# A change to a kernel

A Trainium2 kernel in raw Bass. Each change is traced through the code before it is run; then its result is given, and at the end why.

## The inputs

From the reference program:

~~~python
D_MODEL = 1024
BATCH = 1
SEQ = 512
DEPTH = 2
N_MIXERS = 2
HEAD_DIM = 64
N_HEADS = D_MODEL // HEAD_DIM
N_KV_HEADS = N_HEADS // 4
GROUP = N_HEADS // N_KV_HEADS
Q_DIM = N_HEADS * HEAD_DIM
KV_DIM = N_KV_HEADS * HEAD_DIM
QKV_DIM = Q_DIM + 2 * KV_DIM
WINDOW = 128
BLOCK = 128
ROT_DIM = HEAD_DIM // 4
ROPE_THETA = 500000.0
CONV_CH = D_MODEL
CONV_WIDTH = 31
D_FF = 2816
FFN_RES_WEIGHT = 0.5
NORM_EPS = 1e-6
LN_EPS = 1e-5
N_ATTN_LAYERS = (DEPTH + 1) // 2
N_CONV_LAYERS = DEPTH // 2
kernel_name = "hybrid_swa_sink_conformer_conv_macaron"
_drawn_inputs = setup_inputs
def setup_inputs(seed: int = 0) -> dict:
    key = jax.random.key(seed)
    ks = jax.random.split(key, 20)
    def nrm(k, shape, scale):
        return jax.random.normal(k, shape, jnp.float32) * scale
    na, nc = N_ATTN_LAYERS, N_CONV_LAYERS
    return {
        "x": nrm(ks[0], (BATCH, SEQ, D_MODEL), 1.0),
        "norm_pre": 1.0 + nrm(ks[1], (DEPTH, 3, D_MODEL), 0.05),
        "norm_post": 1.0 + nrm(ks[2], (DEPTH, 3, D_MODEL), 0.05),
        "w_ffn_in": nrm(ks[3], (DEPTH, 2, D_MODEL, 2 * D_FF), D_MODEL ** -0.5),
        "w_ffn_out": nrm(ks[4], (DEPTH, 2, D_FF, D_MODEL), D_FF ** -0.5),
        "attn_w_qkv": nrm(ks[5], (na, D_MODEL, QKV_DIM), D_MODEL ** -0.5),
        "attn_b_qkv": nrm(ks[6], (na, QKV_DIM), 0.02),
        "attn_w_o": nrm(ks[7], (na, Q_DIM, D_MODEL), Q_DIM ** -0.5),
        "attn_b_o": nrm(ks[8], (na, D_MODEL), 0.02),
        "attn_sinks": nrm(ks[9], (na, N_HEADS), 0.5),
        "conv_w_pw1": nrm(ks[10], (nc, D_MODEL, 2 * CONV_CH), D_MODEL ** -0.5),
        "conv_b_pw1": nrm(ks[11], (nc, 2 * CONV_CH), 0.02),
        "conv_w_dw": nrm(ks[12], (nc, CONV_WIDTH, CONV_CH), CONV_WIDTH ** -0.5),
        "conv_b_dw": nrm(ks[13], (nc, CONV_CH), 0.02),
        "conv_ln_g": 1.0 + nrm(ks[14], (nc, CONV_CH), 0.05),
        "conv_ln_b": nrm(ks[15], (nc, CONV_CH), 0.02),
        "conv_w_pw2": nrm(ks[16], (nc, CONV_CH, D_MODEL), CONV_CH ** -0.5),
        "conv_b_pw2": nrm(ks[17], (nc, D_MODEL), 0.02),
    }
def setup_inputs(seed=0):
    import zlib
    import numpy as np
    out = dict(_drawn_inputs(seed))
    spreads = {}
    factors = {'attn_sinks': 3.917, 'conv_b_pw1': 4.851, 'conv_ln_b': 5.182, 'conv_b_pw2': 3.273}
    for name, (base, spread) in spreads.items():
        noise = np.random.default_rng([zlib.crc32(name.encode()), seed]).standard_normal(out[name].shape)
        drawn = base * np.exp(spread * noise) if base else spread * noise
        out[name] = __import__('jax').numpy.asarray(drawn.astype(out[name].dtype))
    for name, factor in factors.items():
        out[name] = (out[name] * factor).astype(out[name].dtype)
    return out
~~~

## The kernel

This version passes the check below. Parts that the changes do not touch are left out, as marked.

~~~python
from contextlib import ExitStack
import numpy as np
import concourse.bass as bass
from concourse import mybir
F32 = mybir.dt.float32
F32R = mybir.dt.float32r
BF16 = mybir.dt.bfloat16
ALU = mybir.AluOpType
ACT = mybir.ActivationFunctionType
AX = mybir.AxisListType
P = 128
D = 1024
T = 512
KD = D // P
# ... lines 15 to 17 left out
HEADS, KV, HD = 16, 4, 64
GROUP = HEADS // KV
ROT, THETA = HD // 4, 500000.0
NB = T // P
CW = 31
RING = 4
BLK = 8
SLOT = BLK * P
EPS, LN_EPS = 1e-6, 1e-5
PH = 4
# ... lines 28 to 33 stand in the diff
NAT = 2
CONVS = KD - NAT
EARLY = 4
SUBS = 6
HALF_WEIGHT = (0, 2, 3, 5)
FFN_SLOTS = 2 * KF + KD * len(FFN_GROUPS)
QKV_SLOTS, DOWN_SLOTS, PW1_SLOTS = 12, KD, 2 * KD
FFN0 = 0
QKV = FFN0 + FFN_SLOTS
# ... lines 43 to 50 left out
for _name, _n in (("pre", SUBS * KD), ("post", SUBS * KD), ("b_qk", 10), ("b_o", KD), ("b_pw1", 2 * KD),
                  ("ln_g", KD), ("ln_b", KD), ("b_pw2", KD),
# ... lines 53 to 55 left out
N_COLS = _at
# ... lines 57 to 59 left out
def build_program(nc, stream, xT, cols_in, rope_c, rope_s, ident_in, ident_b_in, mask_in, mats_in, conv_in,
                  u_dram, z_dram, outT):
    ctx = ExitStack()
    with ctx:
        def sb(name, shape, dt=F32):
            return ctx.enter_context(nc.sbuf_tensor(name, shape, dt))
        def sem(name):
            return ctx.enter_context(nc.semaphore(name))
# ... lines 68 to 76 left out
        sq = sb("sq_tmp", [P, 2, T])
        r_pre = sb("r_pre", [P, T])
        cols = sb("cols", [P, N_COLS])
        rc, rs = sb("rope_cos", [P, T]), sb("rope_sin", [P, T])
# ... lines 81 to 84 left out
        qT = sb("qT", [P, KD, T])
        kT = sb("kT", [P, 2, T])
# ... lines 87 to 96 left out
        u = [Vf[:, i * T:(i + 1) * T] for i in range(2)]
        al = a_lo[:, :, :].bitcast(F32).rearrange("p a n -> p (a n)")
        ug = al[:, 0:2 * GROUPS * (PAD + NT)].rearrange("p (i g n) -> p i g n", i=2, g=GROUPS)
        conv_c = sb("conv_consts", [P, P + CONVS * GROUPS + NAT * (CW + 1) + P + PH - 1])
        same_q, b_dw = conv_c[:, 0:P], conv_c[:, P:P + CONVS * GROUPS]
        at = P + CONVS * GROUPS
        w_nat = [[conv_c[:, at + c * CW + i:at + c * CW + i + 1] for i in range(CW)] for c in range(NAT)]
        at += NAT * CW
        b_nat = [conv_c[:, at + c:at + c + 1] for c in range(NAT)]
        at += NAT
        phase = [conv_c[:, at + PH - 1 - q:at + PH - 1 - q + P] for q in range(PH)]
# ... lines 108 to 114 stand in the diff
        kf = kT[:, :, :].rearrange("p a n -> p (a n)")
        zg = [z.rearrange("p (g n) -> p g n", g=GROUPS) for z in
              (kf[:, 0:T], kf[:, T:2 * T], rc[:, :], rs[:, :], U[:, 1, :], G[:, 1, :])]
        zsq_sum, *zsq = [z.rearrange("p (g n) -> p g n", g=GROUPS) for z in (G[:, 0, :], U[:, 0, :], ss[:, :])]
        m0, dl, var = sb("mean_early", [P, NT]), sb("mean_rest", [P, NT]), sb("var", [P, NT])
        dl_sq, std = m0, var
        early = sq[:, 0, :].rearrange("p (j n) -> p j n", j=EARLY)
        y = qT
        yv = y[:, :, :].rearrange("p a n -> p (a n)")
        u_nat = [yv[:, NAT * T + c * (CW - 1 + T):NAT * T + (c + 1) * (CW - 1 + T)] for c in range(NAT)]
        nat_acc = [y[:, KD - NAT + c, :] for c in range(NAT)]
        nat_sq, nat_sum = nat_acc, sq[:, 1, :]
        first_raw = qT[:, :, :].rearrange("p a n -> p (a n)").rearrange("p (s n) -> p s n", s=RING)
        warm = U[:, 0, :].bitcast(BF16)
        bank = [ctx.enter_context(nc.psum_tensor(f"bank{i}", [P, T], F32)) for i in range(6)]
        pair = ctx.enter_context(nc.psum_tensor("bank67", [P, 2, T], F32))
        bank += [pair[:, 0, :], pair[:, 1, :]]
        STAT, BCAST, BCAST_B = bank[4], bank[5], bank[0]
        FIRST_BANKS = 6, 7, 2, 3
        A_BANKS, B_BANKS = (6, 7), (0, 1)
        WO_BANKS = 4, 5
        A_LAST, B_LAST, BCAST_LAST = (6, 7, 0), (1, 2, 3), bank[0]
        OUT_BANKS = 6, 7, 1, 2
        PE_OUT, PE_FULL = len(OUT_BANKS), 2
        gains = [G[:, :, :].rearrange("p a n -> p (a n)")[:, k * P:(k + 1) * P] for k in range(PE_OUT)]
        last_sq = sq[:, 1, :], sq[:, 0, :], U[:, 0, :]
        def keys(n):
            return 2 * P if n else P
# ... lines 143 to 157 left out
        s_evac = sem("slot_evacuated")
# ... lines 159 to 164 left out
        s_bc, s_rpre = sem("rms_broadcast"), sem("r_pre_ready")
# ... lines 166 to 174 left out
        s_mats = [sem(f"tap_matrix_loaded{i}") for i in range(MATS)]
# ... lines 176 to 180 left out
        s_cv, s_zg = sem("group_convolved"), sem("z_groups_ready")
# ... lines 182 to 184 left out
        s_m0mm, s_m0, s_zc = sem("early_mean_summed"), sem("early_mean_ready"), sem("z_centred")
# ... lines 186 to 193 left out
        HALVES = slice(0, T // 2), slice(T // 2, T)
        def col(name, i):
            return cols[:, COLS[name] + i:COLS[name] + i + 1]
        def blk(ring, s, k, width=P):
            return ring[:, s, k * width:(k + 1) * width]
        block = ctx.enter_context(nc.Block())
        @block.sync
        def _(sp):
            PRE = SUBS * KD
            sp.dma_start(cols[:, 0:PRE], cols_in[:, 0:PRE]).then_inc(s_pre, 16)
            for k in range(KD):
                at = slice(k * P, (k + 1) * P)
                sp.dma_start(h[:, k, :], xT[at, :]).then_inc(s_h0[k], 16)
                sp.dma_start(first_raw[:, :, at], stream[0:RING, :, at].rearrange("s p n -> p s n")
                             ).then_inc(s_raw0[k], 16)
                if k == 2:
                    sp.dma_start(cols[:, PRE:], cols_in[:, PRE:]).then_inc(s_cols, 16)
            for s in range(RING):
                sp.dma_start(raw[:, s, :], stream[RING + s, :, :]).then_inc(s_raw[s], 16)
            def load(n, s):
                sp.wait_ge(s_lo, n + (1 - RING))
                sp.dma_start(raw[:, s, :], stream[bass.ds(n, 1), :, :].rearrange("a p n -> p (a n)")
                             ).then_inc(s_raw[s], 16)
            def loads(turn0, turn1):
                with sp.Fori(turn0, turn1) as i:
                    for s in range(RING):
                        load(RING * i + s, s)
# ... lines 221 to 237 stand in the diff
                sp.dma_start(by_groups(z_dram, i), zg[i]).then_inc(s_zd[i % 4], 16)
            def load_y(i):
                sp.wait_ge(s_zd[i % 4], 16 * (i // 4 + 1))
                sp.dma_start(y[:, NAT + i, :], z_dram[i, :, :]).then_inc(s_y[NAT + i], 16)
            conv_turn = (PW1 + 2 * RING) // RING
            loads(2, conv_turn)
            for j in range(KD):
                n = PW1 + 2 * RING + 2 * j
# ... lines 246 to 249 left out
                if j == 0:
                    sp.wait_ge(s_root, 3 * 4 + 1)
                    load_matrices(0)
                if j >= NAT:
                    store_u(j - NAT)
                    load_groups(j - NAT)
            load_matrices(CONVS - 1)
            for i in range(EARLY):
                store_z(i)
            sp.wait_ge(s_nat, NAT)
            for i in range(EARLY):
                load_y(i)
            store_z(4)
            sp.wait_ge(s_sqmm, 1)
# ... lines 264 to 267 left out
            def store(done, first, m, tok):
                sp.wait_ge(done, (SUBS - 1) * KD + m - first + 1)
                sp.dma_start(outT[m * P:(m + 1) * P, tok], h[:, m, tok]).then_inc(s_out, 16)
# ... lines 271 to 274 left out
            sp.wait_ge(s_out, 16 * (KD - PE_FULL + KD - PE_OUT + PE_OUT))
        @block.gpsimd
        def _(pool):
# ... lines 278 to 282 left out
            def swap(c, x):
                half = ROT // 2
                pool.wait_ge(s_qb, c + 1)
                for o in range(0, P, HD):
                    pool.dma_start(swapped[c][o:o + half, :], x[o + half:o + ROT, :]).then_inc(s_swap[c], 16)
                    pool.dma_start(swapped[c][o + half:o + ROT, :], x[o:o + half, :]).then_inc(s_swap[c], 16)
# ... lines 289 to 295 left out
            for i in range(2):
                nc.gpsimd.memset(ug[:, i, :, 0:PAD], 0.0).then_inc(s_zeros, 1)
# ... lines 298 to 301 left out
        def _(pe):
# ... lines 303 to 348 left out
            def four_slots(n0, x, out, hi_ready, lo_ready):
                for k in range(KD - 2):
                    pe.wait_ge(*hi_ready(k))
                    for s in range(RING):
                        if k == 0:
                            pe.wait_ge(s_lo, n0 + s + 1)
                            pe.wait_ge(s_evac, n0 + s - RING + 1)
# ... lines 356 to 366 left out
            def first_four(n0, sub):
# ... lines 368 to 370 left out
                def upper(k, tok):
                    for s in range(RING):
                        if k == 0 and tok == A:
                            pe.wait_ge(s_lo, n0 + s + 1)
                            if s == 0:
                                pe.wait_ge(s_evac0, 2 * sub)
                                pe.wait_ge(s_evac, n0 - RING)
                        for part in range(2):
                            nc.tensor.matmul(bank[FIRST_BANKS[s]][:, tok], w[KD * s + k][part], x_hi[:, k, tok],
                                             start=(k == 0 and tok == A and part == 0), stop=False,
                                             skip_group_check=True)
# ... lines 382 to 384 left out
                for k in range(KD):
# ... lines 386 to 389 left out
                    if k == 4:
                        pe.wait_ge(s_diag, 3 * sub)
                        pe.wait_ge(s_evac, n0)
# ... lines 393 to 429 left out
            def body(n, s):
                pe.wait_ge(s_lo, n + 1)
                pe.wait_ge(s_evac, n + (1 - RING))
# ... lines 433 to 441 left out
            def down_slot(n, s, blocks=KD, ready=None):
                pe.wait_ge(s_lo, n + 1)
                pe.wait_ge(s_evac, n + (1 - RING))
# ... lines 445 to 450 left out
            def last_slot(n, s, blocks=KD):
                pe.wait_ge(s_lo, n + 1)
                pe.wait_ge(s_evac, n + (1 - RING))
# ... lines 454 to 465 left out
            def last_two(n0, sub, blocks=KD):
# ... lines 467 to 473 left out
                pe.wait_ge(s_evac, n0 + 6)
                for i in range(2):
                    s = 2 + i
                    for k in range(blocks):
# ... lines 478 to 483 left out
                        if (i, k) == (1, 0):
                            pe.wait_ge(s_diag, 3 * sub + 2)
                            pe.wait_ge(s_rpre, sub + 1)
# ... lines 487 to 500 left out
            def last_three(n0, blocks):
                A, B = HALVES
                sub = SUBS - 1
                for i in range(3):
                    s = 1 + i
                    pe.wait_ge(s_lo, n0 + 6 + i)
                    if i == 2:
                        pe.wait_ge(s_evac, n0 + 5)
# ... lines 509 to 512 left out
                for i in range(3):
                    s = 1 + i
                    for k in range(blocks):
# ... lines 516 to 523 left out
                        if (i, k) == (1, 1):
                            pe.wait_ge(s_diag, 3 * sub + 2)
                            pe.wait_ge(s_rpre, sub + 1)
                            broadcast(BCAST, range(NB // 2)).then_inc(s_bc, 1)
                    last.then_inc(s_mm, 1)
            def output():
                A, B = HALVES
                sub, done = SUBS - 1, [0, 0]
                def residual(k, tok):
                    nc.tensor.matmul(bank[OUT_BANKS[k]][:, tok], ident[:, :], h[:, k, tok], start=True, stop=False,
                                     skip_group_check=True)
                def gained(k, half):
# ... lines 536 to 539 left out
                    nc.tensor.matmul(bank[OUT_BANKS[k]][:, tok], gains[k], f[:, k, tok], start=False, stop=True,
                                     skip_group_check=True).then_inc(s_sum, 1)
# ... lines 542 to 556 left out
                pe.wait_ge(s_evac, SLOTS)
# ... lines 558 to 574 left out
            def qkv(n0, sub):
# ... lines 576 to 579 left out
                for half in range(2):
                    n, s = n0 + 10 + half, 2 + half
                    pe.wait_ge(s_lo, n + 1)
                    for t in range(NB):
                        if half == 0 and t % 2 == 0:
                            pe.wait_ge(s_evac, n0 + 7 + t // 2)
# ... lines 586 to 597 left out
            def scores(t):
# ... lines 599 to 601 left out
                if t == 0:
                    pe.wait_ge(s_rpre, 2)
                if t == 1:
                    pe.wait_ge(s_evac, QKV + 10)
# ... lines 606 to 618 left out
            def attention():
# ... lines 620 to 628 left out
                def values(t):
# ... lines 630 to 632 left out
                    if t == 0:
                        pe.wait_ge(s_v, 2)
                        pe.wait_ge(s_evac, QKV + QKV_SLOTS)
# ... lines 636 to 666 left out
                        out_product(0, 1)
                    if t == steps - 2:
                        out_product(1, 2)
                    if t == steps - 1:
                        out_product(2, 4)
                values(steps - 1)
                out_product(4, KD)
                for m in range(2, KD - 2):
# ... lines 675 to 694 stand in the diff
                        ins = nc.tensor.matmul(out[:, 0:NT], same_q, src[:, g, :], start=(first and g == 0),
                                               stop=(last and g == GROUPS - 1))
                    return ins
                def sum_early():
                    pe.wait_ge(s_rpre, sub + 1)
                    for j in range(EARLY):
                        pe.wait_ge(s_early, j + 1)
                        last = nc.tensor.matmul(BCAST[:, 0:NT], same_q, early[:, j, :], start=(j == 0),
                                                stop=(j == EARLY - 1))
                    last.then_inc(s_m0mm, 1)
                def sum_rest(j):
                    pe.wait_ge(s_zc, j + 1)
                    sum_groups(BCAST, zg[j], False, j == CONVS - 1).then_inc(s_dlmm, 1)
                def sum_direct(out, src, ready, first):
                    pe.wait_ge(s_nsum, ready)
                    for q in range(PH):
                        ins = nc.tensor.matmul(out[:, 0:NT], phase[q], src[:, q * NT:(q + 1) * NT],
                                               start=(first and q == 0), stop=False)
                    return ins
                def sum_squares(added):
                    if added:
                        pe.wait_ge(s_root, 3 * sub + 1)
                        sum_direct(STAT, nat_sq[0], 2, True)
                        pe.wait_ge(s_zsqadd, CONVS - 2)
                        sum_groups(STAT, zsq_sum, False, False)
                        return
                    pe.wait_ge(s_zsq, CONVS)
                    sum_groups(STAT, zsq[(CONVS - 1) % 2], False, True).then_inc(s_sqmm, 1)
                first_body(n0, sub)
                body(n0 + 6, 2)
                for i in range(EARLY):
                    for n in range(2 * i + 7, 2 * i + 9):
                        body(n0 + n, n % RING)
# ... lines 728 to 744 stand in the diff
                for q in range(PH):
                    ins = nc.tensor.matmul(out[:, q * NT:(q + 1) * NT], ident[:, q:q + 1].broadcast_to([P, P]),
                                           v[:, :], start=True, stop=True)
                return ins
            def layer_norm():
                pe.wait_ge(s_dl, 1)
                spread_phases(bank[6], dl).then_inc(s_lbc, 1)
                keep_warm(6, out=5)
# ... lines 753 to 769 left out
        @block.scalar
        def _(act):
# ... lines 772 to 789 left out
            def keep_r_pre(sub):
                act.wait_ge(s_bc, 3 * sub + 1)
                nc.scalar.activation(r_pre[:, :], BCAST[:, :], ACT.Copy).then_inc(s_rpre, 1)
            def sqrt_table():
                nc.scalar.activation(tiny[:, 0:1], eps[:, 0:1], ACT.Sqrt)
            def pair_steps(n, s, turn, q, chunk, first=False, second=True):
                if not first:
                    next_slot(n, s, turn)
                act.wait_ge(s_evac, n + 1)
# ... lines 799 to 804 left out
            def down(n0, last_of=None):
# ... lines 806 to 812 left out
                for m in range(KD - 3 if final else KD - 2):
# ... lines 814 to 818 left out
                    act.wait_ge(s_evac, n + 1)
# ... lines 820 to 837 left out
            def last_boundary():
# ... lines 839 to 847 left out
                for i in range(3):
                    act.wait_ge(s_evac, SLOTS - 2 + i)
# ... lines 850 to 861 left out
            def boundary(sub, n0):
                root_of(3 * sub + 2, slice(0, NB // 2))
                for k in range(KD):
                    act.wait_ge(s_ha, KD * sub + k + 1)
                    x_part(sub + 1, k, HALVES[0], s_xa)
                    if k == 1:
                        for i in range(2):
                            act.wait_ge(s_evac, n0 - 1 + i)
# ... lines 870 to 901 left out
            def qkv(n0):
                for c in range(QKV_SLOTS):
# ... lines 904 to 906 left out
                    if 1 <= c <= 10:
                        act.wait_ge(s_evac, n)
# ... lines 909 to 916 left out
            def exps(t):
# ... lines 918 to 920 left out
                for b in range(2):
                    for cc in range(2):
                        j = 2 * b + cc
                        nc.scalar.activation(prob[t % 2][:, j, 2 * P - keys(t // 4):],
                                             scored(bank[(4, 0)[t % 2] + b], t // 4)[:, cc, :], ACT.Exp,
                                             bias=neg_m[:, t % 2, j:j + 1], scale=HD ** -0.5,
                                             accum_out=row_sum[:, t % 2, j:j + 1])
                nc.scalar.activation(sink_e[:, t % 2, :], sink_in[:, t % 2, :], ACT.Exp).then_inc(s_exp, 1)
            def attention():
                def copy_blocks(t):
# ... lines 931 to 934 left out
                    nc.scalar.activation(probT[t % 2][:, kb0:, :], pair[:, kb0:, :], ACT.Copy).then_inc(s_tb, 1)
# ... lines 936 to 949 left out
            def conv(n0):
                def square(j):
                    act.wait_ge(s_zc, j + 1)
                    if j >= 3:
                        act.wait_ge(s_zsqadd, j - 2)
                    nc.scalar.activation(zsq[j % 2] if j else zsq_sum, zg[j], ACT.Square).then_inc(s_zsq, 1)
                for j in range(KD):
# ... lines 957 to 960 left out
                    act.wait_ge(s_evac, n + 1)
                    g = G[:, j % 2, :]
                    nc.scalar.activation(g, g, ACT.Sigmoid, bias=col("b_pw1", KD + j)).then_inc(s_sig, 1)
# ... lines 964 to 970 left out
                nc.scalar.activation(std[:, :], var[:, :], ACT.Sqrt, bias=eps[:, 1:2]).then_inc(s_lroot, 1)
                nc.scalar.activation(tiny[:, 1:2], eps[:, 0:1], ACT.Silu)
                for m in range(KD):
                    act.wait_ge(s_z, m + 1)
                    nc.scalar.activation(f[:, m, :].rearrange("p (n q) -> p q n", q=PH),
                                         y[:, m, :].rearrange("p (q n) -> p q n", q=PH), ACT.Silu,
                                         bias=col("ln_b", m), scale=col("ln_g", m)).then_inc(s_zact, 1)
# ... lines 978 to 982 left out
            for k in range(KD):
                at = slice(k * P, (k + 1) * P)
# ... lines 985 to 987 left out
                if k < KD - 1:
                    nc.scalar.activation(w_hi[:, :, at], first_raw[:, :, at], ACT.Copy).then_inc(s_hi0, 1)
                else:
                    for s in range(RING):
                        nc.scalar.activation(w_hi[:, s, at], first_raw[:, s, at], ACT.Copy).then_inc(s_hi, 1)
# ... lines 993 to 1010 left out
        def _(dve):
# ... lines 1012 to 1024 left out
            def invert(count, at=slice(0, NB)):
# ... lines 1026 to 1028 left out
                nc.vector.reciprocal(r_col[:, at], root_col[:, at]).then_inc(s_diag, 1)
# ... lines 1030 to 1034 left out
            def add_h_square(sub, k):
# ... lines 1036 to 1038 left out
                nc.vector.tensor_tensor(f[:, 0, :], f[:, 0, :], f[:, k, :], ALU.add).then_inc(s_hacc, 1)
            def scale_to(dst, out, n, rpre=None):
                dve.wait_ge(s_mm, n + 1)
                if rpre:
                    dve.wait_ge(s_rpre, rpre)
                nc.vector.tensor_tensor(dst, out[:, :], r_pre[:, :], ALU.mult).then_inc(s_evac, 1)
            def pair_steps(n, s, q, chunk, rpre, out, first=False, second=True):
# ... lines 1046 to 1050 left out
                dve.wait_ge(s_evac, n + 2)
# ... lines 1052 to 1064 left out
            def evacuate(n, s, m, how):
                dve.wait_ge(s_mm, n + 1)
                to_f(s, m, how).then_inc(s_evac, 1)
            def add_f_square(sub, m):
# ... lines 1069 to 1071 left out
                nc.vector.tensor_tensor(ss[:, :], ss[:, :], sq[:, m % 2, :], ALU.add).then_inc(s_facc, 1)
# ... lines 1073 to 1077 left out
            def down(n0, how, last_of=None):
# ... lines 1079 to 1093 left out
                if final:
                    add_f_square(sub, 4)
                    for i in range(3):
                        dve.wait_ge(s_mm0, 2 * sub + 1 + i)
                        to_f(A_LAST[i], 5 + i, how, HALVES[0]).then_inc(s_evac0, 1)
                        if i:
                            dve.wait_ge(s_fsq, 10 * sub + 5 + i)
                            dve.wait_ge(s_facc, 7 * sub + 3 + i)
                            nc.vector.tensor_tensor(ss[:, HALVES[0]], ss[:, HALVES[0]], last_sq[i - 1][:, HALVES[0]],
                                                    ALU.add).then_inc(s_facc, 1)
# ... lines 1104 to 1115 left out
            def add_residual(sub, k, tok, done):
                dve.wait_ge(s_dve, chain[0])
                nc.vector.scalar_tensor_tensor(out=h[:, k, tok], in0=f[:, k, tok], scalar=col("post", sub * KD + k),
                                               in1=h[:, k, tok], op0=ALU.mult, op1=ALU.add).then_inc(done, 1)
            def last_boundary():
# ... lines 1121 to 1123 left out
                def last_evacuated(i):
                    dve.wait_ge(s_mm, SLOTS - 2 + i)
                    to_f(B_LAST[i], 5 + i, "add", HALVES[1]).then_inc(s_evac, 1)
# ... lines 1127 to 1147 left out
            def boundary(sub, n0, how):
# ... lines 1149 to 1151 left out
                for k in range(KD):
                    scale_by_rms(k, A, BCAST)
                    add_residual(sub, k, A, s_ha)
                    if k == 1:
                        for i in range(2):
                            dve.wait_ge(s_mm, n0 - 1 + i)
                            to_f(B_BANKS[i], 6 + i, how, B).then_inc(s_evac, 1)
# ... lines 1159 to 1193 left out
            def qkv(n0):
                dve.wait_ge(s_const, CONSTS)
                def rotate(c):
# ... lines 1197 to 1200 left out
                    nc.vector.tensor_tensor(x, U[:, 0, :], U[:, 1, :], ALU.add).then_inc(s_rope, 1)
# ... lines 1202 to 1219 left out
                for t in range(NB):
                    nc.vector.scalar_tensor_tensor(out=V[:, t, :], in0=v_out(t),
                                                   scalar=r_col[:, t:t + 1],
                                                   in1=cols[:, COLS["b_v"]:COLS["b_v"] + 2 * P],
                                                   op0=ALU.mult, op1=ALU.add).then_inc(s_evac if t % 2 else s_v, 1)
# ... lines 1225 to 1240 left out
            def normalise(t):
# ... lines 1242 to 1245 left out
                for j in range(4):
                    at = slice(2 * P - keys(t // 4), 2 * P)
# ... lines 1248 to 1250 left out
            def attention():
                def out_lo(t):
                    n, cp = divmod(t, 4)
                    at = slice(2 * cp, 2 * cp + 2), slice(n * P, (n + 1) * P)
                    dve.wait_ge(s_ohi, t + 1)
                    nc.vector.tensor_tensor(a_lo[:, at[0], at[1]],
                                            bank[2 + t % 2][:, 0:2 * P].rearrange("p (c q) -> p c q", c=2),
                                            a_hi[:, at[0], at[1]].bitcast(F32), ALU.subtract).then_inc(s_o, 1)
# ... lines 1259 to 1268 left out
            def conv(n0):
                def gate(j):
                    dve.wait_ge(s_sig, j + 1)
                    if j < NAT:
                        nc.vector.scalar_tensor_tensor(out=u_nat[j][:, CW - 1:], in0=U[:, j % 2, :],
                                                       scalar=col("b_pw1", j), in1=G[:, j % 2, :],
                                                       op0=ALU.add, op1=ALU.mult).then_inc(s_u, 1)
                        return
                    if j >= NAT + 2:
                        dve.wait_ge(s_ud[j % 2], 16 * ((j - NAT) // 2))
                    nc.vector.scalar_tensor_tensor(out=u[j % 2].rearrange("p (q n) -> p n q", q=PH),
                                                   in0=U[:, j % 2, :].rearrange("p (n q) -> p n q", q=PH),
# ... lines 1281 to 1286 stand in the diff
                                            m0[:, None, :].broadcast_to([P, GROUPS, NT]), ALU.subtract
# ... lines 1288 to 1301 stand in the diff
                                            ALU.subtract).then_inc(s_zc, 1)
                def add_squares(j):
                    dve.wait_ge(s_zsq, j + 1)
                    if j >= 2:
                        dve.wait_ge(s_zsqadd, j - 1)
                    nc.vector.tensor_tensor(zsq_sum, zsq_sum, zsq[j % 2], ALU.add).then_inc(s_zsqadd, 1)
                def taps(k0, count):
                    for k in range(k0, k0 + count):
                        i, c = divmod(k, NAT)
                        if k == 0:
                            dve.wait_ge(s_u, NAT)
                            dve.wait_ge(s_zeros, 4 + NAT)
                        if i == 0:
                            ins = nc.vector.tensor_scalar(nat_acc[c], u_nat[c][:, 0:T], w_nat[c][0], b_nat[c],
                                                          ALU.mult, ALU.add)
                        else:
                            dve.wait_ge(s_tap, k - NAT + 1)
                            ins = nc.vector.scalar_tensor_tensor(out=nat_acc[c], in0=u_nat[c][:, i:i + T],
                                                                 scalar=w_nat[c][i], in1=nat_acc[c],
                                                                 op0=ALU.mult, op1=ALU.add)
                        ins.then_inc(s_tap, 1)
                    return k0 + count
                def direct_centred(c):
                    dve.wait_ge(s_tap, NAT * CW)
                    dve.wait_ge(s_m0bc, 1)
                    nc.vector.tensor_tensor(y[:, c, :].rearrange("p (q n) -> p q n", q=PH),
                                            nat_acc[c].rearrange("p (n q) -> p q n", q=PH),
                                            BCAST.rearrange("p (q n) -> p q n", q=PH), ALU.subtract
                                            ).then_inc(s_nat, 1)
                k = 0
                for j in range(KD):
                    for e in range(2):
# ... lines 1334 to 1345 left out
                        if e == 0 and j >= RING:
                            dve.wait_ge(s_zg, j - RING + 1)
# ... lines 1348 to 1363 left out
                dve.wait_ge(s_nat, NAT)
                nc.vector.tensor_tensor(nat_sum, y[:, 0, :], y[:, 1, :], ALU.add).then_inc(s_nsum, 1)
                bias_less_mean(4)
                dve.wait_ge(s_nsq, NAT)
                nc.vector.tensor_tensor(nat_sq[0], nat_sq[0], nat_sq[1], ALU.add).then_inc(s_nsum, 1)
# ... lines 1369 to 1374 left out
                dve.wait_ge(s_dlmm, 1 + CONVS - EARLY)
                nc.vector.tensor_scalar(dl[:, :], BCAST[:, 0:NT], 1.0 / D, None, ALU.mult).then_inc(s_dl, 1)
# ... lines 1377 to 1405 left out
            for k in range(KD):
                at = slice(k * P, (k + 1) * P)
# ... lines 1408 to 1420 left out
            for sub in HALF_WEIGHT:
                at = cols[:, COLS["post"] + sub * KD:COLS["post"] + (sub + 1) * KD]
# ... lines 1423 to 1443 left out
def down_slots(w):
    k = w.shape[0] // P
    out = np.zeros((KD, P, BLK, P), w.dtype)
    out[:, :, :k] = w.reshape(k, P, KD, P).transpose(2, 1, 0, 3)
    return out.reshape(KD, P, SLOT)
def ffn_slots(w_in, w_out):
    pairs = np.stack([up_slots(w_in[:, :FF]), up_slots(w_in[:, FF:])], 1)
    parts, c = [], 0
    for chunks in FFN_GROUPS:
        parts.append(pairs[c:c + chunks].reshape(2 * chunks, P, SLOT))
        parts.append(down_slots(w_out[c * P:(c + chunks) * P]))
        c += chunks
    return parts
def tables():
    pos = np.arange(T, dtype=np.float32)
    inv = np.float32(THETA) ** (-np.arange(0, ROT, 2, dtype=np.float32) / np.float32(ROT))
    ang = pos[None, :] * inv.astype(np.float32)[:, None]
    rc, rs = np.ones((P, T), np.float32), np.zeros((P, T), np.float32)
    r = ROT // 2
    for o in range(0, P, HD):
        rc[o:o + r] = rc[o + r:o + ROT] = np.cos(ang)
        rs[o:o + r], rs[o + r:o + ROT] = -np.sin(ang), np.sin(ang)
    q, k = np.arange(P)[:, None], np.arange(2 * P)[None, :]
    diff = q + P - k
    band = (diff >= 0) & (diff < P)
    mask = np.repeat(np.where(band, 0.0, -1e30).astype(np.float32)[:, None], 2, 1)
    return rc, rs, np.eye(P, dtype=np.float32), mask
def tap_matrices(w):
    out = np.zeros((KD, GROUPS, GC, PH, SHIFTS, GC, PH), w.dtype)
    c = np.arange(GC)
    w = w.reshape(CW, KD, GROUPS, GC)
    for m in range(SHIFTS):
        for p in range(PH):
            for q in range(PH):
# ... lines 1478 to 1484 stand in the diff
def kernel(x, norm_pre, norm_post, w_ffn_in, w_ffn_out, attn_w_qkv, attn_b_qkv, attn_w_o, attn_b_o, attn_sinks,
           conv_w_pw1, conv_b_pw1, conv_w_dw, conv_b_dw, conv_ln_g, conv_ln_b, conv_w_pw2, conv_b_pw2):
    import concourse.bacc as bacc
    import ml_dtypes
    from concourse.bass_utils import run_bass_kernel_spmd
# ... lines 1490 to 1495 stand in the diff
    qk_cols = np.concatenate([q_dim + np.arange(kv_dim), q_cols])
    w_v = w_qkv[0][:, q_dim + kv_dim:].reshape(2, 4, P, kv_dim).transpose(0, 2, 1, 3).reshape(2, P, SLOT)
    pw1 = np.stack([up_slots(w_pw1[0][:, :D]), up_slots(w_pw1[0][:, D:])], 1).reshape(2 * KD, P, SLOT)
    stream = np.concatenate(
# ... lines 1500 to 1516 stand in the diff
    ins = {"stream": stream, "xT": np.ascontiguousarray(x[0].T), "cols_in": np.ascontiguousarray(col_in),
           "rope_c": rc, "rope_s": rs, "ident_in": ident, "ident_b_in": ident.astype(bf),
           "mask_in": mask.astype(bf), "mats_in": tap_matrices(w_dw.reshape(CW, D))[NAT:],
           "conv_in": np.concatenate([same_q, b_groups[:, NAT * GROUPS:], *direct], 1)}
    nc = bacc.Bacc("TRN2", target_bir_lowering=False, num_devices=1, dynamic_dma_scratch_size=4096)
    args = [nc.dram_tensor(n, a.shape, mybir.dt.from_np(a.dtype), kind="ExternalInput").ap() for n, a in ins.items()]
    out = nc.dram_tensor("outT", (D, T), F32, kind="ExternalOutput").ap()
    scratch = [nc.dram_tensor(n, (KD, P, T), F32).ap() for n in ("u_scratch", "z_scratch")]
    build_program(nc, *args, *scratch, out)
    r = run_bass_kernel_spmd(nc, [ins], core_ids=[0])
    return np.ascontiguousarray(r.results[0]["outT"].T)[None]
~~~

## The check

Each version is built for the chip and then run in the instruction-level simulator with its race detector on. The run must end, and the outputs must be finite and agree with the reference within bounds. A version can fail by a data race, a semaphore race, a deadlock, NaN or inf, wrong values, a read of memory that it has not written, or a refusal by the build. The simulator fills memory that was never written with NaN and refuses most reads of bytes that still belong to an earlier tile.

## Change 1, to the kernel above

~~~diff
--- before.py
+++ after.py
@@ -28,6 +28,8 @@
 NT = T // PH
 GC = P // PH
 GROUPS = P // GC
+HALF = P // 2
+PAIRS = GROUPS // 2
 SHIFTS = (CW - 2 + PH) // PH + 1
 PAD = SHIFTS - 1
 TAPS = SHIFTS * PH
@@ -108,7 +110,7 @@
         extra = sb("tap_matrix", [P, SHIFTS * P])
         spare = extra[:, 0:2 * T]
         swapped = [*(a_lo[:, k, :].bitcast(F32) for k in range(KD)), spare[:, 0:T], spare[:, T:2 * T]]
-        MAT = SHIFTS * P
+        MAT = 2 * SHIFTS * HALF
         extra2 = sb("tap_matrix2", [P, MAT])
         mats = [*(fv[:, i * MAT:(i + 1) * MAT] for i in range(3)), extra[:, :], extra2[:, :]]
         MATS = len(mats)
@@ -221,17 +223,17 @@
             def by_groups(dram, j):
                 return dram[j, :, :].rearrange("(g c) (q n) -> (c q) g n", g=GROUPS, q=PH)
             def load_matrices(i):
-                for k in range(MATS + GROUPS * (i - 1) if i else 0, min(MATS + GROUPS * i, GROUPS * CONVS)):
+                for k in range(MATS + PAIRS * (i - 1) if i else 0, min(MATS + PAIRS * i, PAIRS * CONVS)):
                     if i:
                         sp.wait_ge(s_cv, k - MATS + 1)
-                    sp.dma_start(mats[k % MATS], mats_in[k // GROUPS, k % GROUPS, :, :]).then_inc(s_mats[k % MATS], 16)
+                    sp.dma_start(mats[k % MATS], mats_in[k // PAIRS, k % PAIRS, :, :]).then_inc(s_mats[k % MATS], 16)
             def store_u(i):
                 sp.wait_ge(s_u, NAT + i + 1)
                 sp.dma_start(u_dram[i, :, :], u[i % 2]).then_inc(s_ud[i % 2], 16)
             def load_groups(i):
                 sp.wait_ge(s_ud[i % 2], 16 * (i // 2 + 1))
                 if i >= 2:
-                    sp.wait_ge(s_cv, GROUPS * (i - 1))
+                    sp.wait_ge(s_cv, PAIRS * (i - 1))
                 sp.dma_start(ug[:, i % 2, :, PAD:], by_groups(u_dram, i)).then_inc(s_ug[i % 2], 16)
             def store_z(i):
                 sp.wait_ge(s_zc, i + 1)
@@ -675,20 +677,24 @@
                     down_slot(WO + m, m % RING)
                 last_two(WO, 1)
             def convolution(n0, sub):
-                def convolve(j, groups=range(GROUPS)):
-                    if 0 in groups:
+                def convolve(j, halves=range(PAIRS)):
+                    if 0 in halves:
                         pe.wait_ge(s_ug[j % 2], 16 * (j // 2 + 1))
                         if j == 0:
                             pe.wait_ge(s_zeros, 4)
                         if j >= 2:
                             pe.wait_ge(s_zg if j - 2 < EARLY else s_zc, j - 1)
-                    for g in groups:
-                        k = GROUPS * j + g
+                    for i in halves:
+                        k = PAIRS * j + i
                         pe.wait_ge(s_mats[k % MATS], 16 * (k // MATS + 1))
                         for m in range(SHIFTS):
-                            last = nc.tensor.matmul(bank[6 + j % 2][:, g * NT:(g + 1) * NT],
-                                                    mats[k % MATS][:, m * P:(m + 1) * P],
-                                                    ug[:, j % 2, g, m:m + NT], start=(m == 0), stop=(m == PAD))
+                            for odd, rows, out in ((0, 0, 0), (0, 1, 1), (1, 0, 1), (1, 1, 0)):
+                                at, to = slice(rows * HALF, (rows + 1) * HALF), slice(out * HALF, (out + 1) * HALF)
+                                block = odd * SHIFTS + m
+                                last = nc.tensor.matmul(pair[to, odd, (j % 2 * PAIRS + i) * NT:(j % 2 * PAIRS + i + 1) * NT],
+                                                        mats[k % MATS][at, block * HALF:(block + 1) * HALF],
+                                                        ug[at, j % 2, 2 * i + odd, m:m + NT],
+                                                        start=(m == 0), stop=(m == PAD), skip_group_check=True)
                         last.then_inc(s_cv, 1)
                 def sum_groups(out, src, first, last):
                     for g in range(GROUPS):
@@ -728,17 +734,16 @@
                     convolve(i)
                 body(n0 + 15, 3)
                 sum_early()
-                convolve(4, range(0, 2))
+                convolve(4, range(0, 1))
                 pe.wait_ge(s_m0, 1)
                 spread_phases(BCAST, m0).then_inc(s_m0bc, 1)
-                convolve(4, range(2, 4))
-                convolve(5, range(0, 2))
+                convolve(4, range(1, 2))
+                convolve(5, range(0, 1))
                 pe.wait_ge(s_nat, NAT)
                 sum_direct(BCAST, nat_sum, 1, True).then_inc(s_dlmm, 1)
                 sum_rest(4)
-                convolve(5, range(2, 3))
+                convolve(5, range(1, 2))
                 sum_squares(True)
-                convolve(5, range(3, 4))
                 sum_rest(5)
                 sum_squares(False)
             def spread_phases(out, v):
@@ -1281,6 +1286,11 @@
                                                    scalar=col("b_pw1", j),
                                                    in1=G[:, j % 2, :].rearrange("p (n q) -> p n q", q=PH),
                                                    op0=ALU.add, op1=ALU.mult).then_inc(s_u, 1)
+                def by_pairs(z):
+                    return z.rearrange("p (i odd) n -> p odd i n", odd=2)
+                def convolved(j):
+                    return pair[:, :, j % 2 * PAIRS * NT:(j % 2 + 1) * PAIRS * NT].rearrange(
+                        "p odd (i n) -> p odd i n", i=PAIRS)
                 def bias_less_mean(j):
                     nc.vector.tensor_tensor(zg[j],
                                             b_dw[:, GROUPS * j:GROUPS * (j + 1), None].broadcast_to([P, GROUPS, NT]),
@@ -1288,14 +1298,12 @@
                                             ).then_inc(s_bm, 1)
                 def centred(j):
                     dve.wait_ge(s_bm, j - EARLY + 1)
-                    dve.wait_ge(s_cv, GROUPS * (j + 1))
-                    nc.vector.tensor_tensor(zg[j], bank[6 + j % 2][:, :].rearrange("p (g n) -> p g n", g=GROUPS),
-                                            zg[j], ALU.add).then_inc(s_zc, 1)
+                    dve.wait_ge(s_cv, PAIRS * (j + 1))
+                    nc.vector.tensor_tensor(by_pairs(zg[j]), convolved(j), by_pairs(zg[j]), ALU.add).then_inc(s_zc, 1)
                 def biased(j):
-                    dve.wait_ge(s_cv, GROUPS * (j + 1))
-                    nc.vector.tensor_tensor(zg[j], bank[6 + j % 2][:, :].rearrange("p (g n) -> p g n", g=GROUPS),
-                                            b_dw[:, GROUPS * j:GROUPS * (j + 1), None].broadcast_to([P, GROUPS, NT]),
-                                            ALU.add).then_inc(s_zg, 1)
+                    dve.wait_ge(s_cv, PAIRS * (j + 1))
+                    bias = b_dw[:, GROUPS * j:GROUPS * (j + 1), None].broadcast_to([P, GROUPS, NT])
+                    nc.vector.tensor_tensor(by_pairs(zg[j]), convolved(j), by_pairs(bias), ALU.add).then_inc(s_zg, 1)
                 def centre(j):
                     dve.wait_ge(s_zg, j + 1)
                     nc.vector.tensor_tensor(zg[j], zg[j], m0[:, None, :].broadcast_to([P, GROUPS, NT]),
@@ -1478,7 +1486,13 @@
                 tap = CW - 1 + PH * (m - PAD) + p - q
                 if 0 <= tap < CW:
                     out[:, :, c, p, m, c, q] = w[tap]
-    return out.reshape(KD, GROUPS, P, SHIFTS * P)
+    out = out.reshape(KD, PAIRS, 2, 2, HALF, SHIFTS, 2, HALF)
+    out = np.stack([out[:, :, :, r, :, :, r] for r in range(2)], 2)
+    return out.transpose(0, 1, 2, 4, 3, 5, 6).reshape(KD, PAIRS, P, 2 * SHIFTS * HALF)
+def convolved_order():
+    r = np.arange(D)
+    swapped = (r // P >= NAT) & (r // GC % 2 == 1)
+    return np.where(swapped, r ^ (GC // 2), r)
 def group_tables():
     i = np.arange(P)
     return (i[:, None] % PH == i[None, :] % PH).astype(np.float32)
@@ -1490,6 +1504,7 @@
     given = dict(locals())
     (x, norm_pre, norm_post, w_ffn_in, w_ffn_out, w_qkv, b_qkv, w_o, b_o, sinks, w_pw1, b_pw1, w_dw, b_dw, ln_g, ln_b,
      w_pw2, b_pw2) = (np.asarray(given[n]) for n in kernel.__code__.co_varnames[:kernel.__code__.co_argcount])
+    order = convolved_order()
     heads = [head_of(c // 2, b, c % 2) for c in range(KD) for b in range(2)]
     q_cols = np.concatenate([np.arange(hd * HD, (hd + 1) * HD) for hd in heads])
     q_dim, kv_dim = HEADS * HD, KV * HD
@@ -1500,17 +1515,17 @@
         ffn_slots(w_ffn_in[0, 0], w_ffn_out[0, 0])
         + [up_slots(w_qkv[0][:, qk_cols]), w_v, down_slots(w_o[0][q_cols])]
         + ffn_slots(w_ffn_in[0, 1], w_ffn_out[0, 1]) + ffn_slots(w_ffn_in[1, 0], w_ffn_out[1, 0])
-        + [pw1, down_slots(w_pw2[0])] + ffn_slots(w_ffn_in[1, 1], w_ffn_out[1, 1]))
+        + [pw1, down_slots(w_pw2[0][order])] + ffn_slots(w_ffn_in[1, 1], w_ffn_out[1, 1]))
     def cols(v):
         return v.reshape(-1, P).T
     sink_order = [head_of(cp, b, cc) for cp in range(4) for b in range(2) for cc in range(2)]
     col_in = np.concatenate(
-        [cols(norm_pre), cols(norm_post), cols(b_qkv[0][qk_cols]), cols(b_o), cols(b_pw1), cols(ln_g), cols(ln_b),
+        [cols(norm_pre), cols(norm_post), cols(b_qkv[0][qk_cols]), cols(b_o), cols(b_pw1), cols(ln_g[0][order]), cols(ln_b[0][order]),
          cols(b_pw2),
          np.broadcast_to(sinks[0][sink_order], (P, HEADS)), np.broadcast_to(b_qkv[0][q_dim + kv_dim:], (P, kv_dim))], 1)
     rc, rs, ident, mask = tables()
     same_q = group_tables()
-    b_groups = np.broadcast_to(b_dw.reshape(KD * GROUPS, GC, 1), (KD * GROUPS, GC, PH)).reshape(KD * GROUPS, P).T
+    b_groups = np.broadcast_to(b_dw[0][order].reshape(KD * GROUPS, GC, 1), (KD * GROUPS, GC, PH)).reshape(KD * GROUPS, P).T
     direct = (*(w_dw.reshape(CW, D)[:, c * P:(c + 1) * P].T for c in range(NAT)), cols(b_dw[0])[:, :NAT],
               np.broadcast_to((np.arange(P + PH - 1) % PH == PH - 1).astype(np.float32), (P, P + PH - 1)))
     bf = ml_dtypes.bfloat16
~~~

### Trace

1. The diff, hunk by hunk.
 - Constants: HALF=64, PAIRS=2 (GROUPS=4, NT=128, GC=32, SHIFTS=9).
 - `MAT = 2*SHIFTS*HALF`.
 - `load_matrices` and `load_groups`: counts move from GROUPS to PAIRS (`s_mats`, `s_cv`).
 - `convolve`: four 64x64 matmuls per shift into `pair` (banks 6 and 7).
 - PE tail: `convolve(4)` and `convolve(5)` are split differently.
 - DVE: `by_pairs`, `convolved`; `centred` and `biased` read both banks.
 - Host: matrix packing, `convolved_order`, and permuted `w_pw2`, `ln_g`, `ln_b`, `b_groups`.

2. Sizes. MAT = 2*9*64 = 1152, the old SHIFTS*P, so `extra`, `extra2` and the three slices of `fv` (3456 of 4096 columns) keep their extents. The host array is (KD, PAIRS, 128, 1152). No growth.

3. Packing. `out` becomes (KD, pair, odd, r, 64, m, r', 64). Taking r=r' with plain ints keeps the axis order; stack and transpose give rows (r, 64) and columns (odd, m, 64). Tap rows are (c,p) and columns (c',q) with c=c', so the dropped off-diagonal halves are zero. The kernel reads `block = odd*SHIFTS+m` at rows `at`. It matches.

4. Is the output swap followed everywhere? For odd groups, rows 0-63 (c 0..15) go to partitions 64-127 and the others to 0-63. `r ^ (GC//2)` flips c by 16 where r//32 is odd and r//P >= NAT. Bias, `ln_g`, `ln_b` and the rows of `w_pw2` follow the same order; the first two chunks stay. `same_q` depends on the partition mod 4, and 64 is a multiple of 4, so the sums are unchanged. Values agree.

5. Matrix loads. i=0 loads k=0..4; i=1 loads k=5,6 waiting for `s_cv` 1,2; i=3 loads 9,10 waiting for 5,6; i=4 loads 11 waiting for 7; i=5 is empty. All 12 are loaded, and a load for i waits at most for 2i, the end of `convolve(i-1)`. `convolve(j)` needs up to 2j+1, which is at most 4+2i already for i=j-1. The last wait, k=11, is for 16*3 on buffer 1, after loads 1, 6, 11. No cycle. The `ug` reuse wait 2*(i-1) covers `convolve(i-2)`.

6. Operand legality. Weights [64,64] and data [64,128] start at partition 0 or 64 together; outputs start at 0 or 64. `centred` has one PSUM and one SBUF input, three free dimensions on each side. The broadcast bias splits as steps (1, 2, 0) over (odd, i, n). The name `block` is local to `convolve`, so later `@block.scalar` is untouched.

7. Do the four concurrent tiles collide with each other? Row tile 0 writes bank 6 partitions 0-63 and bank 7 partitions 64-127; row tile 1 writes the complements. The Trainium skill's PSUM page puts the measured collision at bank x quadrant, and no quadrant of a bank gets both row tiles. Its quoted AWS guide is stricter, by bank alone; the measured rule leaves these apart.

8. Accumulation bits. `start=(m == 0)` clears bits over the bank and the written quadrants. Within one bank and half only one group is open at a time; i=0 finishes its nine shifts before i=1 starts. Finished columns keep data. Correct sums.

9. `s_cv` rides on the fourth matmul at m=8. TensorE matmuls complete in order, so it covers the other three.

10. First use of bank 7 now falls in `convolve(0)`. It follows the bodies for n=7 and 8; `body(n0+8)` waits for `s_evac` n0+5, so slots n0..n0+4 are evacuated, which includes FIRST_BANKS 6 and 7.

11. What separates one convolution from the previous one's reader? Before, `bank[6 + j % 2]` gave j and j+1 different banks. Now j selects only columns: j=4 uses columns 0-255 of banks 6 AND 7, j=5 uses columns 256-511 of the same two. The reuse wait is unchanged: `pe.wait_ge(s_zg if j - 2 < EARLY else s_zc, j - 1)`. It covers j-2, hence the same bytes, but not the reader of j-1.

12. Run it at the end. PE: `convolve(4, range(1, 2))` raises `s_cv` to 10, then `convolve(5, range(0, 1))` waits for `s_ug[1]`, `s_zg` >= 4 and `s_mats[0]` (k=10, loaded after `s_cv` 6). None depends on `centred(4)`. DVE: `centred(4)` waits for `s_bm` 1 and `s_cv` 10, then reads both banks on all partitions. Its call site is left out. The printed prerequisites before it (`s_nat`, `s_nsq`) do not need the end of `convolve(5, range(0,1))`; `s_m0bc` was raised before it. PE next meets `sum_rest(4)`, waiting for `s_zc` 5, so only i=1 of j=5 is ordered after the read. The 36 matmuls of i=0 are not.

13. Earlier trips. `convolve(1)` needs no `s_zg` at all, while `biased(0)` may read once `s_cv` is 2. `body(n0+10)` waits only for evacuations through slot n0+6 (DVE j=3, e=0). Where `biased` is called is left out, so whether that orders it is not shown. `convolve(3)` waits for `s_zg` 2, not for `biased(2)`.

14. Does disjointness of columns save it? The PSUM page says a TensorE write and a VectorE read in one bank x quadrant collide even at disjoint columns, and says to guard by bank x quadrant. The kernel elsewhere separates halves by bank (`A_LAST, B_LAST = (6, 7, 0), (1, 2, 3)`, `BCAST_B = bank[0]`), a separation the new layout gives up.

15. The shortened tail: `convolve(5, range(1, 2))` now precedes `sum_squares(True)`, so `s_cv` 12 comes earlier than its old counterpart; `centred(5)` gets it and `sum_rest(5)` follows. No deadlock. `spread_phases(bank[6], dl)` follows `s_dl`, which is after `sum_rest(5)` and thus `centred(5)`.

16. Weighing. Values, packing, counts and operand shapes close. The one open fault is the bank sharing of consecutive convolutions: PE writes for j+1 and the DVE read of j are not ordered by the reuse wait, plainest for `convolve(5, range(0, 1))` against `centred(4)`. The forecast is a data race of the PSUM bank kind. The doubt is whether the check counts by bank or by bytes, and whether unseen call sites keep the accesses apart in time.

Verdict before the run: it fails with a data race (chance of passing: 36 in 100).

### Result

The version failed with a data race.

~~~text
PsumBankConflict: PSUM bank conflict (core 0): PE WRITE(bank67) and the earlier DVE READ(bank67) both use PSUM bank 6, partitions 0-31, and nothing orders them: the earlier instruction is DVE instruction #1120 and engine PE is only synchronized with DVE instructions through #1102.
Prior Instruction I-12062 : DVE TensorTensor wait:S[group_convolved]>=2 out=[dt.float32@kT_set:[[1024, 128], [128, 2], [256, 2], [1, 128]]] in=[dt.float32@bank67_set:[[1024, 128], [512, 2], [1, 256]], dt.float32@conv_consts_set+128:[[347, 128], [1, 2], [2, 2], [0, 128]]] op=AluOpType.add  update:S[z_groups_ready]++1
Current Instruction I-5441 :  PE Matmult wait:S[tap_matrix_loaded2]>=16 out=[dt.float32@bank67_set+256:[[1024, 64], [1, 128]]] in=[dt.float32@a_lo_set+544:[[4096, 64], [1, 128]], dt.float32@f_out_set+2304:[[4096, 64], [1, 64]]] start_tensor_calc=True stop_tensor_calc=False tile_size=(64, 64) tile_position=(0, 0) 
~~~

## Trying a fix

Step 13 names it. The DVE read I-12062, waiting for `group_convolved` >= 2, is `biased(0)`; the PE write I-5441, at offset +256 under `tap_matrix_loaded2`, opens `convolve(1)`. Every `convolve(j)` needs the reader of j-1, which also covers `centred(4)` from step 12.

~~~diff
--- before.py
+++ after.py
@@ -683,6 +683,6 @@
                         if j == 0:
                             pe.wait_ge(s_zeros, 4)
-                        if j >= 2:
-                            pe.wait_ge(s_zg if j - 2 < EARLY else s_zc, j - 1)
+                        if j >= 1:
+                            pe.wait_ge(s_zg if j - 1 < EARLY else s_zc, j)
                     for i in halves:
                         k = PAIRS * j + i
~~~

The waits become `s_zg` 1 to 4 for j=1 to 4 and `s_zc` 5 for j=5, each ahead of the first write to banks 6 and 7. The new risk is a deadlock. `biased(j - 1)` needs only matmuls already issued, and DVE's `s_zg` waits suggest its calls come early enough. `centred(4)` needs `s_cv` 10, raised before `convolve(5, range(0, 1))`; its left-out call likely waits for nothing later. A hidden second bank conflict is the lesser doubt. Chance of passing: 84 in 100.

The patched version passed the check.

The pass confirms that no reported fault remains and that the new waits close no deadlock; it was not run on a chip. The patch cures the fault: all six convolutions keep banks 6 and 7. It gives up the overlap of `convolve(j)` with the read of j-1. "Every `convolve(j)`" holds from j=1, as j=0 has no predecessor. The forecast's view of where `biased` and `centred(4)` are called was a guess at left-out lines.

## Why change 1 failed

The rule is in the message and the PSUM page of the Trainium skill: a TensorE write and a VectorE read in one bank and 32-partition quadrant collide, disjoint columns included. Before the change, alternating banks let a wait for j-2 suffice. A run on a chip could be harmed: the page measured error 1004, mostly with wrong read data, when such accesses overlap. Whether they overlap here was not tested.

The trace in hindsight. Steps 11 and 14 decided it. Step 13 touched the reported pair but left it open because the call sites are left out; step 16 called `convolve(5, range(0, 1))` against `centred(4)` plainest, a pair that the message does not name.

Step 12 is false in "PE next meets `sum_rest(4)`": `pe.wait_ge(s_nat, NAT)` and `sum_direct(BCAST, nat_sum, 1, True)`, with its `s_nsum` wait, come first.

The result settles step 16's doubt: the checker counts by bank and partitions, not bytes. It also settles step 13's: nothing unseen orders the first pair.

To carry over. When a PSUM output changes from alternating banks to column ranges of shared banks, recheck each reuse wait against every access by another engine to the bank and quadrant, including the immediately preceding iteration's read, not only the reader of the same columns.
